# A change to a kernel

A Trainium2 kernel in Tile. Each change is traced through the code before it is run; then its result is given, and at the end why.

## The inputs

From the reference program:

~~~python
D_MODEL = 1024
BATCH = 1
SEQ = 256
DEPTH = 2
GRID_W = 64
CTX_LEN = 256
N_MIXERS = 4
GROUP_W = D_MODEL // N_MIXERS
HEAD_DIM = 64
N_HEADS = GROUP_W // HEAD_DIM
CONV_W = 4
CONV_PAD = (CONV_W // 2, CONV_W - 1 - CONV_W // 2)
LRU_C = 8.0
RWKV_LORA_W = 32
RWKV_LORA_A = 32
RWKV_LORA_G = 64
RWKV_GN_EPS = 64e-5
CHUNK = 64
D_FF = 2816
N_EXPERTS = 8
TOP_K = 2
D_FF_EXPERT = 1408
MOE_BLOCK = 256
N_DENSE = (DEPTH + 1) // 2
N_MOE = DEPTH // 2
EPS = 1e-6
A_COLS = 2 * GROUP_W
B_COLS = 3 * GROUP_W + 2 * RWKV_LORA_W + 2 * RWKV_LORA_A + RWKV_LORA_G
C_COLS = 4 * GROUP_W + 4 * N_HEADS
D_COLS = 4 * GROUP_W + 4 * N_HEADS
OFF_B = A_COLS
OFF_C = OFF_B + B_COLS
OFF_D = OFF_C + C_COLS
IN_COLS = OFF_D + D_COLS
kernel_name = 'hybrid_group_diffusion_trunk'
_first_inputs = setup_inputs
_narrow_inputs = setup_inputs
~~~

The reference program's inputs, by name, type and shape:

~~~text
x: float32 [1, 256, 1024]
c: float32 [1, 1024]
ctx: float32 [1, 256, 1024]
c_ctx: float32 [1024]
mod_w: float32 [2, 1024, 6144]
mod_b: float32 [2, 6144]
norm_mix_g: float32 [2, 1024]
norm_ffn_g: float32 [2, 1024]
w_in: float32 [2, 1024, 3552]
w_out: float32 [2, 1024, 1024]
lru_conv_w: float32 [2, 4, 256]
lru_conv_b: float32 [2, 256]
lru_w_a: float32 [2, 2, 4, 64, 64]
lru_b_a: float32 [2, 2, 256]
lru_w_x: float32 [2, 2, 4, 64, 64]
lru_b_x: float32 [2, 2, 256]
lru_lambda: float32 [2, 2, 256]
rwkv_mu: float32 [2, 2, 960]
rwkv_w_up: float32 [2, 2, 32, 256]
rwkv_w0: float32 [2, 2, 256]
rwkv_a_up: float32 [2, 2, 32, 256]
rwkv_a0: float32 [2, 2, 256]
rwkv_g_up: float32 [2, 64, 256]
rwkv_k_k: float32 [2, 256]
rwkv_k_a: float32 [2, 256]
rwkv_r_k: float32 [2, 256]
rwkv_ln_g: float32 [2, 256]
rwkv_ln_b: float32 [2, 256]
mlstm_i_b: float32 [2, 2, 4]
mlstm_f_b: float32 [2, 2, 4]
mlstm_norm_g: float32 [2, 256]
gdn_conv_w: float32 [2, 4, 768]
gdn_a_log: float32 [2, 2, 4]
gdn_dt_bias: float32 [2, 2, 4]
gdn_norm_g: float32 [2, 256]
ffn_w_gate: float32 [1, 1024, 2816]
ffn_w_up: float32 [1, 1024, 2816]
ffn_w_down: float32 [1, 2816, 1024]
moe_router: float32 [1, 1024, 8]
moe_w_gate: float32 [1, 8, 1024, 1408]
moe_w_up: float32 [1, 8, 1024, 1408]
moe_w_down: float32 [1, 8, 1408, 1024]
final_norm_g: float32 [1024]
~~~

## The kernel

This version passes the check below. Parts that the changes do not touch are left out, as marked.

~~~python
import math
from contextlib import ExitStack
import numpy as np
import concourse.bass as bass
import concourse.tile as tile
from concourse import mybir
from concourse._compat import with_exitstack
F32 = mybir.dt.float32
F32R = mybir.dt.float32r
BF = mybir.dt.bfloat16
I32 = mybir.dt.int32
AF = mybir.ActivationFunctionType
ALU = mybir.AluOpType
AX = mybir.AxisListType
PSUM = bass.MemoryType.PSUM
DRAM = bass.MemoryType.DRAM
P = 128
L = 2
D = 1024
T = 256
G = 256
H = 4
HD = 64
GRID = 64
ROWS = T // GRID
DFF = 2816
NE = 8
DFE = 1408
NFT = DFF // P
NFE = DFE // P
EPS = 1e-6
GN_EPS = 64e-5
HW_ = 0.5 * math.exp(-0.5)
NEG = -1e30
# ... lines 35 to 40 stand in the diff
    rng = lambda a, n: list(range(a, a + n))
    m += rng(OFF_B + 768, 128)
    misc = rng(OFF_B + 896, 64)
    for d in range(2):
        misc += rng(OFF_C + 1024 + (2 + d) * 4, 4)
        misc += rng(OFF_D + 1024 + d * 4, 4)
        misc += rng(OFF_D + 1024 + (2 + d) * 4, 4)
        misc += rng(OFF_C + 1024 + d * 4, 4)
        misc += [-1] * 16
    m += misc
    m += rng(OFF_B, 768)
    m += rng(OFF_D, 1024)
# ... lines 53 to 57 left out
NT_IN = 28
PVN = {}
# ... lines 60 to 69 left out
def _consts():
    cols, off = [], 0
    def add(name, a):
        nonlocal off
        a = np.asarray(a, np.float32).reshape(P, -1)
        CSTN[name] = (off, a.shape[1])
        cols.append(a)
        off += a.shape[1]
    p = np.arange(P)
    q = p % 64
    i = np.arange(64)
    add("ident", np.eye(P))
    add("id2", q[:, None] == i[None])
    add("bones", (p[:, None] // 64 == p[None, :] // 64))
    add("ind2", p[:, None] // 64 == np.arange(2)[None])
# ... lines 85 to 88 left out
    add("id16", np.arange(32)[None, None, :] == 2 * np.arange(16)[None, :, None] + ((p % 32) // 16)[:, None, None])
    t = np.arange(T)
# ... lines 91 to 120 left out
    add("one", np.full((P, 1), 1.0))
    add("half", np.full((P, 1), 0.5))
    return np.concatenate(cols, 1)
CST = _consts()
def _negmasks():
    p = np.arange(P)
    q, i = (p % 64)[:, None], np.arange(64)[None]
    pi, ii = p[:, None], p[None]
    g = np.where(np.stack([q <= i, q >= i], 1), 0.0, NEG)
    m = np.where(np.stack([pi <= ii, pi >= ii], 1), 0.0, NEG)
    return np.concatenate([g.reshape(P, -1), m.reshape(P, -1)], 1).astype(np.float32)
CSTM = _negmasks()
def cat(t, off, ap):
    b = t[:] if not isinstance(t, bass.AP) else t
    return bass.AP(tensor=b.tensor, offset=b.offset + off, ap=[list(b.ap[0])] + [list(a) for a in ap])
# ... lines 136 to 139 left out
def iter_chain(name, first, second):
    for _ in first:
        yield name + "0"
    for _ in second():
        yield name + "1"
class Trunk:
    def __init__(self, ctx, tc, t, dbg=None):
# ... lines 147 to 162 left out
        self.ident = self.k("ident")
        self.bones = self.k("bones")
        self.one = self.k("one")
        self.ind2 = self.k("ind2")
        self.identr = self.cp.tile([P, P], F32R, name="identr")
        nc.scalar.copy(self.identr, self.ident)
# ... lines 169 to 173 left out
    def ph(self, label):
        pass
    def nm(self, b):
        self.n += 1
        return f"{b}_{self.n}"
# ... lines 179 to 184 left out
    def ps(self, i=None, shape=(P, 512)):
        if i is None:
            i = self.turn1 = 1 - self.turn1
        return self.pm.tile(list(shape), F32, name=self.nm("pc"), tag=f"pc{i}", bufs=1)
    def ps2(self, i=None):
        if i is None:
            i = self.turn2 = 1 - self.turn2
        return self.pm.tile([P, 2, 512], F32, name=self.nm("pm"), tag=f"pm{i}", bufs=1)
    def pjt(self, n="pj"):
        return self.pj.tile([P, 512], F32, name=self.nm(n), tag="pj")
    turn1 = turn2 = 0
    def mm(self, out, lhsT, rhs, start=True, stop=True):
        self.nc.tensor.matmul(out, lhsT, rhs, start=start, stop=stop)
# ... lines 198 to 200 left out
    def wsplit(self, src, k, n, tag="w"):
        nc = self.nc
        w = self.w32p.tile([P, self.WMAX[0]], F32, name=self.nm("w"), tag="w32", bufs=self.WB[0])
        hi = self.wp.tile([P, self.WMAX[1]], F32R, name=self.nm("whi"), tag="whi", bufs=self.WB[1])
        lo = self.wp.tile([P, self.WMAX[1]], F32R, name=self.nm("wlo"), tag="wlo", bufs=self.WB[1])
        w, hi, lo = w[:, 0:k * n], hi[:, 0:k * n], lo[:, 0:k * n]
        nc.sync.dma_start(w.rearrange("p (k n) -> p k n", k=k), src)
        nc.scalar.copy(hi, w)
        nc.vector.tensor_sub(lo, w, hi.bitcast(F32))
        return hi.rearrange("p (k n) -> p k n", k=k), lo.rearrange("p (k n) -> p k n", k=k)
# ... lines 211 to 214 left out
    def mm3(self, out, wh, wl, xh, xl, first, last):
        self.mm(out, wh, xh, start=first, stop=False)
        self.mm(out, wh, xl, start=False, stop=False)
        self.mm(out, wl, xh, start=False, stop=last)
# ... lines 219 to 231 left out
    def mod_block(self, l, j, wide=False):
        self.ph(f'mod{l}')
        nc = self.nc
        ps = self.pjt()
        for k in range(8):
            n = 4 if wide else 2
            for q in range(4 // n):
                if wide:
                    w = self.wk.tile([P, 1024], F32, name=self.nm("mw"), tag="mw", bufs=16)
                else:
                    w = self.w32p.tile([P, self.WMAX[0]], F32, name=self.nm("mw"), tag="w32", bufs=self.WB[0])
# ... lines 243 to 249 left out
        sb = self.w32p.tile([P, self.WMAX[0]], F32, name=self.nm("msb"), tag="w32", bufs=self.WB[0])[:, 0:256]
        nc.vector.tensor_copy(sb, ps[:, 0:256])
        tp = self.pjt()
        for q in range(2):
            nc.tensor.transpose(tp[:, 128 * q:128 * q + 128], sb[:, 128 * q:128 * q + 128], self.ident)
        m = self.modt[l]
        out = cat(m, 8 * j * 2, [[2, 2], [4, 4], [1, 2]])
        src = cat(tp, 0, [[128, 2], [32, 4], [1, 2]])
        o, _ = PVN["modb"]
        b = cat(self.pvt[l], o + 8 * j, [[1, 2], [2, 4], [0, 2]])
        nc.vector.tensor_tensor(out, src, b, op=ALU.add)
# ... lines 261 to 266 left out
        ps = self.ps(side)
# ... lines 268 to 270 left out
    def rsqrt_tiny(self, src, n, scale, eps, side=0, wide=()):
        nc = self.nc
        x, y, w, xh = (self.sm((P, 16), f"rq{i}{side}", 1)[:, 0:n] for i in range(4))
        nc.vector.tensor_scalar(x, src, scale, eps, op0=ALU.mult, op1=ALU.add)
        nc.vector.tensor_scalar(xh, x, -0.5, None, op0=ALU.mult)
        nc.vector.tensor_scalar(y.bitcast(I32), x.bitcast(I32), 1, None, op0=ALU.logical_shift_right)
        nc.vector.tensor_scalar(y.bitcast(I32), y.bitcast(I32), -1, 0x5F3759DF, op0=ALU.mult, op1=ALU.add)
        for it in range(3):
            nc.vector.tensor_tensor(w, y, y, op=ALU.mult)
            nc.vector.tensor_tensor(w, w, xh, op=ALU.mult)
            if wide and it == 2:
                for i, o in enumerate(wide):
# ... lines 283 to 287 left out
    def parts(self, x, n):
        h, lo = self.sm((P, n), "pth", 2, F32R), self.sm((P, n), "ptl", 2, F32R)
# ... lines 290 to 292 left out
    def col_bcast(self, out, parts, j):
        for i, x in enumerate(parts):
            self.mm(out, cat(x, j, [[0, out.shape[0]]]), self.identr, i == 0, i == 1)
    def stat_add(self, k, lo):
        nc = self.nc
        x = self.xT[:, k, lo:512]
        if k == 0:
            self.nacc = self.wk.tile([P, 512], F32, name=self.nm("nacc"), tag="nacc", bufs=1)
            nc.scalar.activation(self.nacc[:, lo:512], x, AF.Square)
            return
        sq = self.wk.tile([P, 512], F32, name=self.nm("nsq"), tag="nsq", bufs=2)
        nc.scalar.activation(sq[:, lo:512], x, AF.Square)
        nc.vector.tensor_tensor(self.nacc[:, lo:512], self.nacc[:, lo:512], sq[:, lo:512], op=ALU.add)
    def rms_rows(self, lo):
        ps = self.ps()
        n = (512 - lo) // 128
        for b in range(n):
            self.mm(ps[:, b:b + 1], self.nacc[:, lo + 128 * b:lo + 128 * b + 128], self.one)
        rn = self.parts(self.rsqrt_tiny(ps[:, 0:n], n, 1.0 / D, EPS), n)
        ps = self.ps()
# ... lines 313 to 315 left out
    def norm(self, l, gname, isc, ish, lo, rs, h32=None):
# ... lines 317 to 319 left out
        for s in range(lo // 256, 2):
            gas[s] = self.sm((P, 8), "nga", 2)
            nc.vector.scalar_tensor_tensor(gas[s], self.modv(l, isc, s), 1.0, self.pv(l, gname, 0, 8),
                                           op0=ALU.add, op1=ALU.mult)
        for k in range(8):
            t = self.wk.tile([P, 512], F32, name=self.nm("nt"), tag="nt", bufs=3)
            nc.vector.tensor_tensor(t[:, lo:512], self.xT[:, k, lo:512], rs[:, lo:512], op=ALU.mult)
            for s in range(lo // 256, 2):
                o = t[:, 256 * s:256 * s + 256]
                ga, sh = gas[s][:, k:k + 1], self.modc(l, ish, s, k)
                if s == 0 and k % 2:
                    nc.vector.tensor_scalar(o, o, ga, sh, op0=ALU.mult, op1=ALU.add)
                else:
                    nc.scalar.activation(o if h32 is None else h32[:, k], o, AF.Identity, scale=ga, bias=sh)
            if h32 is None:
                nc.scalar.copy(self.hh[:, k, lo:512], t[:, lo:512])
                nc.vector.tensor_sub(self.hl[:, k, lo:512], t[:, lo:512], self.hh[:, k, lo:512].bitcast(F32))
    def inproj(self, l, tiles, evac, lat_only=()):
        if sorted(tiles[0:4]) == list(range(4)):
            pss = [self.pjt() for _ in range(2)] + [self.ps(), self.ps()]
            for k in range(8):
                wh, wl = self.wsplit(self.t["w_in0"][l, :, k], 4, P)
                for i in range(4):
                    tl, lo = tiles[i], 256 if i in lat_only else 0
                    self.mm3(pss[i][:, lo:512], wh[:, tl], wl[:, tl], self.hh[:, k, lo:512], self.hl[:, k, lo:512],
# ... lines 345 to 350 left out
        for i, tl in enumerate(tiles):
            if tl < 4:
                continue
            ps = self.pjt()
            lo = 256 if i in lat_only else 0
            for k in range(8):
                if k % 4 == 0:
                    wh, wl = self.wsplit(self.t["w_in"][l, tl - 4, :, k:k + 4], 4, P)
                self.mm3(ps[:, lo:512], wh[:, k % 4], wl[:, k % 4], self.hh[:, k, lo:512], self.hl[:, k, lo:512],
# ... lines 360 to 409 left out
        A.update(c0=c0, w0h=w0h, a0h=a0h, bah=bah, bxh=bxh, ka2=ka2, ka1=ka1, ngh=ngh, gnh=gnh, msb=msb,
                 csc=csc, sp2=sp2)
# ... lines 412 to 435 left out
        return self.wk.tile(list(shape), F32, name=self.nm(tag), tag=tag, bufs=1)
# ... lines 437 to 444 left out
    def cz(self, tag, bufs=2):
        return self.wk.tile([P, 2, 2, 64], F32, name=self.nm(tag), tag=tag, bufs=bufs)
    def sm(self, shape, tag, bufs, dt=F32):
        return self.sp.tile(list(shape), dt, name=self.nm(tag), tag=tag, bufs=bufs)
# ... lines 449 to 461 left out
    def head_sums(self, sq, ps, off=0):
# ... lines 463 to 483 left out
    def gates(self, s, src, carry, res):
# ... lines 485 to 545 left out
        tp = self.ps(1)
# ... lines 547 to 564 left out
        res.update(ro=rows[0], e4=rows[1], cg=cg, cm=cm, mfin=mfin)
        yield
    def inverse(self, lane, regs, qv, off):
# ... lines 568 to 590 left out
        pg = [v8(pgt[:, d]) for d in range(2)]
# ... lines 592 to 631 left out
    def rwkv(self, l, s, sh, state, skip, new):
# ... lines 633 to 648 left out
        ps = self.ps(0)
# ... lines 650 to 678 left out
        nc.vector.tensor_tensor(t8(Dp), t8(S), cat(S, 31, [[513, 2], [64, 8], [0, 64]]), op=ALU.subtract)
        Ep = a4("d")
        nc.scalar.activation(cat(Ep, 1, [[519, 2], [65, 8], [1, 64]]), t8(Dp), AF.Exp, scale=-HW_)
        nc.scalar.activation(cat(Ep, 0, [[584, 2], [65, 8]]), midc, AF.Exp, scale=HW_)
# ... lines 683 to 704 left out
        nc.vector.scalar_tensor_tensor(v2(be), v2(tha), 1.0, cat(kkn, 0, [[0, 2], [1, 512]]), op0=ALU.add, op1=ALU.mult)
# ... lines 706 to 737 left out
        of = b2("b").rearrange("p (d i b) -> p d i b", d=2, i=8)
# ... lines 739 to 754 left out
        for d in range(2):
            pg = self.ps2(0)
# ... lines 757 to 780 left out
        pp = self.ps2(0)
# ... lines 782 to 787 left out
        pp = self.ps2(0)
# ... lines 789 to 800 left out
        if skip:
            pg = self.ps(0)
# ... lines 803 to 810 left out
        else:
            RG = []
            for d in range(2):
                RG.append(a4("bf"[d]).rearrange("p (i a b) -> p i a b", i=8, a=2))
                pg = self.ps2(0)
# ... lines 816 to 833 left out
        for _ in inv:
            yield
        X = self.x64["r"]
# ... lines 837 to 846 left out
        sm = self.cz
# ... lines 848 to 894 left out
        ps = self.ps(0)
# ... lines 896 to 917 left out
        ps = self.ps(0)
        self.head_bcast(ps, rn[0])
        nc.vector.tensor_tensor(ysum, ysum, ps, op=ALU.mult)
# ... lines 921 to 926 left out
        nc.vector.tensor_tensor(v2(bon), v2(pb), sh(2), op=ALU.mult)
# ... lines 928 to 931 left out
    def gdn(self, l, s, u, gt, state, skip, new):
# ... lines 933 to 941 left out
        src = (1, 0)[:nq]
# ... lines 943 to 970 left out
        pg = self.ps2(1)
# ... lines 972 to 980 left out
        pd = self.ps2(1)
        dt = a4("c")
        col = lambda a, c, d, hp: cg[:, a, 4 * c + 2 * d + hp:4 * c + 2 * d + hp + 1]
# ... lines 984 to 992 left out
        at = t8(a4("d"))
        nc.vector.tensor_tensor(at, bd(ks[0]), t8(dt), op=ALU.mult)
# ... lines 995 to 1010 left out
        gate = None if skip else u(3)
# ... lines 1012 to 1050 left out
        for _ in inv:
            yield
        X = self.x64["g"]
# ... lines 1054 to 1056 left out
        sm = self.cz
# ... lines 1058 to 1106 left out
        nc.scalar.activation(v2(tg), gate, AF.Tanh, scale=0.5)
        nc.vector.scalar_tensor_tensor(v2(tg), v2(tg), 1.0, gate, op0=ALU.add, op1=ALU.mult)
# ... lines 1109 to 1113 left out
        ps = self.ps(1)
# ... lines 1115 to 1126 left out
    def yout(self, s, j, t):
# ... lines 1128 to 1132 left out
        hh, hl = self.hh[:, j:j + 2, sl], self.hl[:, j:j + 2, sl]
        self.nc.scalar.copy(hh, t)
        self.nc.vector.tensor_sub(hl, t, hh.bitcast(F32))
    def mlstm(self, l, s, p, gt, lane, state, skip, new):
# ... lines 1137 to 1140 left out
        PS = lambda: self.ps2(side)[:, 0]
# ... lines 1142 to 1150 left out
        for src, dst in ((k, kt), (v, v1[:, :, :, 0:64])):
            tp = PS()
# ... lines 1153 to 1171 left out
        S = f4(b2("e")) if lane == "r" else self.wk.tile([P, 2, 2, 66], F32, name=self.nm("ms"), tag="ms", bufs=1)
# ... lines 1173 to 1199 left out
        for par in range(2):
# ... lines 1201 to 1208 left out
            pd = self.ps2(side)
# ... lines 1210 to 1249 left out
        nc.vector.tensor_reduce(ss, v8(sq), axis=AX.X, op=ALU.add)
# ... lines 1251 to 1258 left out
        tp = PS()
# ... lines 1260 to 1271 left out
    def rglru(self, l, s, p, state, skip, new):
# ... lines 1273 to 1277 left out
        for d in range(2):
            pp = self.ps2(1)
# ... lines 1280 to 1295 left out
        nc.vector.scalar_tensor_tensor(v2(TI), v2(TI), 1.0, cat(u, 0, [[0, 2], [1, 512]]), op0=ALU.add, op1=ALU.mult)
# ... lines 1297 to 1308 left out
        hs = [self.r2(c) for c in ("mc", "md")]
        for d in range(2):
            hf = self.cp.tile([P, 2], F32, name=self.nm("lst"), tag=f"lst{d}", bufs=1) if s == 0 else None
            for j in range(2):
                c, o = slice(256 * j, 256 * j + 256), slice(512 * d + 256 * j, 512 * d + 256 * j + 256)
                rv = (lambda a: cat(a, T - 1, [[-1, T]])) if d else (lambda a: a)
                nc.vector.tensor_tensor_scan(rv(hs[d][:, c]), rv(TA[:, o]), rv(TI[:, o]),
                                             0.0 if s == 0 else state[d][:, j:j + 1], op0=ALU.mult, op1=ALU.add)
                if s == 0:
                    e = 256 * j + (0 if d else T - 1)
                    nc.vector.tensor_copy(hf[:, j:j + 1], hs[d][:, e:e + 1])
            new.append(hf)
        yield
        if not skip:
            g2 = self.r2("ma")
            g2v = v2(g2)
            gate = p(1)
            nc.scalar.activation(g2v, gate, AF.Square)
            nc.vector.tensor_scalar(g2, g2, 0.044715, 1.0, op0=ALU.mult, op1=ALU.add)
            nc.vector.tensor_tensor(g2v, g2v, gate, op=ALU.mult)
            nc.scalar.activation(g2, g2, AF.Tanh, scale=math.sqrt(2.0 / math.pi))
            nc.vector.scalar_tensor_tensor(g2v, g2v, 1.0, gate, op0=ALU.add, op1=ALU.mult)
            nc.vector.tensor_tensor(hs[0], hs[0], hs[1], op=ALU.add)
            nc.vector.scalar_tensor_tensor(g2v, g2v, 0.5, v2(hs[0]), op0=ALU.mult, op1=ALU.mult)
            self.yout(s, 0, g2v)
            yield
    def mixers(self, l, xsrc, xdst):
# ... lines 1336 to 1344 left out
        pd = self.dr.tile([P, NT_IN, 2 * T], F32, name=f"pd{l}")
        def pieces(lane, t0, s):
            have = {}
            def piece(i):
                if i not in have:
                    t = have[i] = self.wk.tile([P, 2, T], F32, name=self.nm("pp"), tag=f"pp{lane}", bufs=self.NPP[lane])
                    j, c = t0 + 2 * i, slice(256 * s, 256 * s + 256)
                    if j == 6:
                        nc.sync.dma_start(t[:, 0], pd[:, j, c])
                        if not (last and s == 0):
                            nc.sync.dma_start(t[0:64, 1], pd[0:64, j + 1, c])
                    else:
                        nc.sync.dma_start(t, pd[:, j:j + 2, c])
                return have[i]
            return piece
        def start(name, unit, t0, *a0):
            st = []
            def run(s, lane):
# ... lines 1363 to 1365 left out
                for _ in unit(l, s, pieces(lane, t0, s), *a0[s], *a, st if s else None, last and s == 0, [] if s else st):
                    yield f"{name}{l}{s}"
                if s:
                    self.left.discard(name)
            for s in range(2):
                lane = self.LATE[l] if s and name == "mlstm" else self.LANE[name]
                self.lanes[lane].append(run(s, lane))
        def project(name, t0, tiles, ev1, lat_only):
            def ev(i, ps):
# ... lines 1375 to 1388 left out
                nc.sync.dma_start(pd[r, t0 + j, lo:512], o[r, lo:512])
            yield from self.inproj(l, [self.WTILE[i] for i in tiles], ev,
                                   [i for i, t in enumerate(tiles) if t - t0 in lat_only and t - t0 != 7] if last else ())
# ... lines 1392 to 1410 left out
        def ev_ml(s, j, o, x):
            if s == 1:
                x, o = self.colmaj(x), o.rearrange("p (c r) -> p c r", r=ROWS)
            nc.scalar.mul(o, x, HD ** -0.5 if j in (2, 3) else 1.0)
# ... lines 1415 to 1419 left out
        def gates():
            raw = self.graw
            for _ in self.gates(0, raw[:, 0:256], None, gts[0]):
                yield f"gates{l}"
            for _ in self.gates(1, raw[:, 256:512], gts[0]["mfin"], gts[1]):
                yield f"gates{l}"
        def proj():
            units = dict(rwkv=(0, [7, 6, 0, 1, 2, 3, 4, 5], ev_rwkv, (0, 1, 7), self.rwkv, ((), ())),
                         gdn=(8, list(range(8, 16)), by_stream(ev_gdn), (0, 1, 6, 7), self.gdn, ((gts[0],), (gts[1],))),
                         mlstm=(16, list(range(16, 24)), by_stream(ev_ml), (0, 1, 6, 7), self.mlstm, ((gts[0],), (gts[1],))),
                         lru=(24, list(range(24, 28)), ev_lru, (2, 3), self.rglru, ((), ())))
            for name in self.ORDER[l]:
                t0, tiles, ev, skip, unit, args = units[name]
                yield from project(name, t0, tiles, ev, skip)
                if name == "rwkv":
                    self.lanes[self.LANE["gates"]].append(gates())
# ... lines 1436 to 1445 left out
        self.spilled, self.left, self.early = set(), {"lru", "rwkv", "mlstm", "gdn"}, []
        part, full = None, len(self.fill[l])
        while self.going or filling or any(self.lanes):
            if self.going:
                self.ph(f"inp{l}")
                self.going = next(pr, "end") != "end"
            pace = next((p for e, p in self.PACE[l] if n < e), self.PACE[l][-1][1])
            n += 1
            credit[3] += pace[3]
            while filling and credit[3] >= 1:
                self.ph(f"modx{l}")
                filling = next(md, "end") != "end"
                credit[3] -= 1
            if part is None and not self.going and len(self.fill[l]) < full - 1 and len(self.left) <= self.PART[l]:
                self.early = [k for i, m in enumerate(("lru", "rwkv", "gdn", "mlstm")) if m not in self.left for k in (2 * i, 2 * i + 1)]
                part = self.outproj_part(l, self.early, xsrc, xdst)
            if part is not None:
                self.ph(f"outp{l}")
                next(part, None)
            for i, q in enumerate(self.lanes):
                credit[i] = min(credit[i], 0) if not q else credit[i] + pace[i]
                while credit[i] >= 1:
                    credit[i] -= 1
                    while q:
                        self.ph(self.lab.get(id(q[0]), "mix"))
                        r = next(q[0], "end")
# ... lines 1472 to 1475 left out
        for _ in part or ():
            pass
# ... lines 1478 to 1486 left out
    WTILE = [T_RKV + i for i in range(6)] + [T_WA, T_MISC] + list(range(8, 28))
    def fetch_y(self, ks, lo):
        nc = self.nc
        for k in ks:
            for q in range(lo // 256, 2):
                if (k - k % 2, q) in self.spilled:
# ... lines 1493 to 1495 left out
                    nc.scalar.copy(self.hh[:, k, sl], t)
                    nc.vector.tensor_sub(self.hl[:, k, sl], t, self.hh[:, k, sl].bitcast(F32))
    def outproj_sum(self, l, m, ks, lo):
        ps = self.pjt()
        i = 0
        while i < len(ks):
            n = next(n for n in (4, 2) if ks[i:i + n] == list(range(ks[i], ks[i] + n)))
            wh, wl = self.wsplit(self.t["w_out"][l, m, :, ks[i]:ks[i] + n], n, P)
            for q in range(n):
                k = ks[i + q]
                self.mm3(ps[:, lo:512], wh[:, q], wl[:, q], self.hh[:, k, lo:512], self.hl[:, k, lo:512],
# ... lines 1507 to 1509 left out
    def outproj_part(self, l, ks, src, dst):
# ... lines 1511 to 1514 left out
        for m in range(8):
            x = self.st2()
            nc.sync.dma_start(x[:, lo:512], src[:, m, lo:512])
# ... lines 1518 to 1533 left out
    def ffn(self, l):
# ... lines 1535 to 1538 left out
        for g in range(NFT // 2):
            if g % 2 == 0:
                pg = [self.ps(), self.ps()] + [self.pjt("pf") for _ in range(2)]
            else:
                pg = [p[:, i] for p in (self.ps2(), self.ps2()) for i in range(2)]
            for k in range(8):
                wh, wl = self.wsplit(self.t["ffn_gu"][g, :, k], 4, P)
                for i in range(4):
                    self.mm3(pg[i], wh[:, i], wl[:, i], self.hh[:, k], self.hl[:, k], k == 0, k == 7)
            for i in range(2):
                f = 2 * g + i
                a = self.wk.tile([P, 512], F32, name=self.nm("fg"), tag="fg", bufs=2)
                nc.scalar.activation(a, pg[2 * i], AF.Silu)
                nc.vector.tensor_tensor(a, a, pg[2 * i + 1], op=ALU.mult)
                nc.scalar.copy(fh[:, f], a)
                nc.vector.tensor_sub(fl[:, f], a, fh[:, f].bitcast(F32))
        for m in range(8):
            ps = self.pjt()
            for f0 in range(0, NFT, 4):
                n = min(4, NFT - f0)
                wh, wl = self.wsplit(self.t["ffn_d"][0, m, :, f0:f0 + n], n, P)
                for k in range(n):
                    f = f0 + k
                    self.mm3(ps, wh[:, k], wl[:, k], fh[:, f], fl[:, f], f == 0, f == NFT - 1)
            self.resid(l, 5, self.xT[:, m], m, ps, 0)
            self.stat_add(m, 0)
    def moe_route(self, h32):
        self.ph('route')
        nc = self.nc
        mp = self.mp
        self.ones_ = cat(self.one, 0, [[0, P]])
        one = lambda n, sh, dt=F32: mp.tile(list(sh), dt, name=n, tag=n, bufs=1)
        mc, ro = self.mcst, self.router
        mk = lambda n: mc[:, MCN[n][0]:MCN[n][0] + MCN[n][1]]
        self.mk = mk
# ... lines 1574 to 1576 left out
        lt = one("lgt", (8, 256))
        nc.vector.tensor_copy(lt, pl[0:8, 0:256])
        pt = self.ps()
        for b in range(2):
            self.mm(pt[:, 8 * b:8 * b + 8], lt[:, 128 * b:128 * b + 128], self.ident[0:8, 0:8])
        lg = one("lg", (P, 2, 8))
        nc.vector.tensor_copy(lg, pt[:, 0:16].rearrange("p (b e) -> p b e", b=2))
        mx = one("mx", (P, 2, 8))
        for b in range(2):
            nc.vector.max(mx[:, b], lg[:, b])
        gt, eq = one("cgt", (P, 2, 8, 8)), one("ceq", (P, 2, 8, 8))
        oth = lg.unsqueeze(2).to_broadcast([P, 2, 8, 8])
        own = lg.unsqueeze(3).to_broadcast([P, 2, 8, 8])
        nc.vector.tensor_tensor(gt, oth, own, op=ALU.is_gt)
        nc.vector.tensor_tensor(eq, oth, own, op=ALU.is_equal)
        tri = mk("tri8").rearrange("p (a b) -> p a b", a=8).unsqueeze(1).to_broadcast([P, 2, 8, 8])
        nc.vector.tensor_tensor(eq, eq, tri, op=ALU.mult)
        nc.vector.tensor_tensor(gt, gt, eq, op=ALU.add)
        rank = one("rank", (P, 2, 8))
        nc.vector.tensor_reduce(rank, gt, axis=AX.X, op=ALU.add)
        s1, s2 = one("s1", (P, 2, 8)), one("s2", (P, 2, 8))
        nc.vector.tensor_scalar(s1, rank, 0.0, None, op0=ALU.is_equal)
        nc.vector.tensor_scalar(s2, rank, 1.0, None, op0=ALU.is_equal)
        w = one("gw", (P, 2, 2))
        nc.vector.tensor_tensor(w[:, :, 1:2], mx[:, :, 1:2], mx[:, :, 0:1], op=ALU.subtract)
        nc.scalar.activation(w[:, :, 1:2], w[:, :, 1:2], AF.Exp)
        nc.vector.tensor_scalar(w[:, :, 0:1], w[:, :, 1:2], 1.0, None, op0=ALU.add)
        nc.vector.reciprocal(w[:, :, 0:1], w[:, :, 0:1])
        nc.vector.tensor_tensor(w[:, :, 1:2], w[:, :, 1:2], w[:, :, 0:1], op=ALU.mult)
        gate, sm = one("gate", (P, 2, 8)), one("selm", (P, 2, 8))
        self.gate = gate
        nc.vector.tensor_tensor(sm, s1, s2, op=ALU.add)
        for b in range(2):
            nc.vector.tensor_scalar(s1[:, b], s1[:, b], w[:, b, 0:1], None, op0=ALU.mult)
            nc.vector.scalar_tensor_tensor(gate[:, b], s2[:, b], w[:, b, 1:2], s1[:, b], op0=ALU.mult, op1=ALU.add)
        pp = self.ps()
# ... lines 1613 to 1629 stand in the diff
                tp = self.ps()
                for k in range(4):
                    nc.tensor.transpose(tp[:, 128 * k:128 * k + 128], h32[:, 4 * q + k, 128 * b:128 * b + 128], self.ident)
                o = slice(512 * q, 512 * q + 512)
# ... lines 1634 to 1667 stand in the diff
                oht[e] = T_("oht", (P, 256), 4, F32R)
                ps = self.ps()
                for b in range(2):
                    nc.tensor.transpose(ps[:, 128 * b:128 * b + 128], oh[:, b, i].bitcast(F32), self.ident)
# ... lines 1672 to 1687 stand in the diff
            tp = self.ps()
            for k in range(n):
                nc.tensor.transpose(tp[:, 128 * k:128 * k + 128], hs[:, 128 * k:128 * k + 128], self.ident)
            v = tp[:, 0:128 * n].rearrange("p (a b) -> p a b", a=n)
# ... lines 1692 to 1702 stand in the diff
                n = 4 if c < 2 else 3
                pg = self.ps2()
                for j in range(2):
# ... lines 1706 to 1712 stand in the diff
                        turn(*late, hth, htl)
                hs = T_("hs", (P, 512), 2)[:, 0:128 * n]
                nc.scalar.activation(hs, pg[:, 0, 0:128 * n], AF.Silu)
                nc.vector.tensor_tensor(hs, hs, pg[:, 1, 0:128 * n], op=ALU.mult)
# ... lines 1717 to 1729 stand in the diff
                        turn(*late, hth, htl)
                        late = None
                    next(more, None)
                    if k0 == 0:
# ... lines 1734 to 1741 stand in the diff
    def final(self):
        nc = self.nc
        self.ph("final")
        fg = self.cp.tile([P, 8], F32, name="fing")
        nc.sync.dma_start(fg, self.t["fin_g"])
        for k in range(8):
            self.stat_add(k, 256)
        rs = self.rms_rows(256)
        y = self.wk.tile([P, 8, 256], F32, name="fy")
        for k in range(8):
            nc.vector.scalar_tensor_tensor(y[:, k], self.xT[:, k, 256:512], fg[:, k:k + 1], rs[:, 256:512],
                                           op0=ALU.mult, op1=ALU.mult)
            if k % 2:
                nc.sync.dma_start(self.t["out"][:, k - 1:k + 1], y[:, k - 1:k + 1])
    WMAX, WB = (512, 512), (3, 2)
    def scope(self, **names):
        es = ExitStack()
        for k, b in names.items():
            setattr(self, k, es.enter_context(self.tc.tile_pool(name=self.nm(k), bufs=b,
                                                                side="right" if k in ("xp", "w32p") else "left")))
        return es
    def run(self, stop=None):
# ... lines 1764 to 1767 left out
        self.hh = hp.tile([P, 8, 512], F32R, name="hh")
        self.hl = hp.tile([P, 8, 512], F32R, name="hl")
        wps = self.scope(wp=1)
        self.w32p = self.wp
        self.identb = self.cp.tile([P, P], BF, name="identb")
        nc.vector.tensor_copy(self.identb, self.ident)
        self.gmaskb = self.cp.tile([P, 2, 64], BF, name="gmaskb")
        self.mmaskb = self.cp.tile([P, 2, 128], BF, name="mmaskb")
        xs = self.scope(xp=1)
# ... lines 1777 to 1783 left out
        for j in range(2):
            for _ in self.mod_block(0, j, True):
                pass
# ... lines 1787 to 1793 left out
        xs.close()
        xsrc = self.t["x_t"]
        for l in range(L):
# ... lines 1797 to 1803 left out
            if stop == ("y", l):
# ... lines 1805 to 1809 left out
                for q, r in ((0, 0), (1, 1), (2, 2), (3, 3), (4, 6), (5, 7), (6, 4), (7, 5)):
                    nc.vector.tensor_add(t[:, r, o:512], self.hh[:, q, o:512].bitcast(F32), self.hl[:, q, o:512].bitcast(F32))
# ... lines 1812 to 1816 left out
            xs = self.scope(xp=1)
            lo = 0 if l < L - 1 else 256
            self.xT = self.xp.tile([P, 8, 512 - lo], F32, name=f"xT{l + 1}")
            if lo:
                self.xT = cat(self.xT, -lo, [[512 - lo, 8], [1, 512]])
                h32 = self.xp.tile([P, 8, 256], F32, name="h32")
                ws = self.scope(w32p=1)
                big = self.w32p
                self.mcst = big.tile([P, MCST.shape[1]], F32, name="mcst")
                nc.sync.dma_start(self.mcst, self.t["mcst"])
                self.router = big.tile([P, 8, 8], F32, name="router")
                nc.sync.dma_start(self.router, self.t["router"])
                self.w32p = self.wp
# ... lines 1830 to 1834 left out
            if l < L - 1:
# ... lines 1836 to 1839 left out
                if stop == ("x", l):
                    nc.sync.dma_start(self.t["out"], self.xT)
                    es.close()
                    xs.close()
                    wps.close()
                    hold.close()
                    return
                rs = self.rms_rows(0)
                self.norm(l + 1, "nmg", 1, 0, 0, rs)
                es.close()
                xs.close()
        self.norm(L - 1, "nfg", 4, 3, 256, rs, h32)
        es.close()
        wps.close()
        mps = self.scope(mp=1)
        es = self.scope(wk=1)
        self.moe_route(h32)
# ... lines 1857 to 1866 stand in the diff
        self.final()
        es.close()
        ws.close()
        xs.close()
        hold.close()
MCN = {}
def _mconsts():
# ... lines 1874 to 1879 stand in the diff
        off += a.shape[1]
        cols.append(a)
    return np.concatenate(cols, 1)
MCST = _mconsts()
def _layout(i):
    f = lambda n: np.asarray(i[n], np.float32)
    tl = lambda a: a.reshape(-1, P).T
    o = {}
    x = np.stack([f("ctx")[0], f("x")[0]])
    o["x_t"] = x.transpose(2, 0, 1).reshape(8, P, 512).transpose(1, 0, 2)
    cv = np.stack([f("c_ctx"), f("c")[0]], -1)
# ... lines 1891 to 1940 left out
    for d in range(2):
        for g, n in enumerate(("lru_w_a", "lru_w_x")):
# ... lines 1943 to 1956 left out
    mg = mg.reshape(NE, 2, 2, 4, P, DFE)
    o["moe_gu"] = mg[..., 0:1024].reshape(NE, 2, 2, 4, P, 2, 512).transpose(0, 5, 1, 2, 4, 3, 6)
    o["moe_gv"] = mg[..., 1024:].transpose(0, 1, 2, 4, 3, 5)
    o["moe_d"] = f("moe_w_down")[0].reshape(NE, NFE, P, 2, 512).transpose(0, 3, 2, 1, 4)
# ... lines 1961 to 1981 left out
~~~

## The check

Each version is built for the chip and then run in the instruction-level simulator with its race detector on. The run must end, and the outputs must be finite and agree with the reference within bounds. A version can fail by a data race, a semaphore race, a deadlock, NaN or inf, wrong values, a read of memory that it has not written, or a refusal by the build. The simulator fills memory that was never written with NaN and refuses most reads of bytes that still belong to an earlier tile. Tile gives a tile its slot at its first write; tiles of one tag take their slots in the order in which the code first writes them, while other ready work may be reordered; a deadlock over slots is found when the kernel is built.

## Change 1, to the kernel above

~~~diff
--- before.py
+++ after.py
@@ -35,6 +35,8 @@
 OFF_B = 512
 OFF_C = OFF_B + 960
 OFF_D = OFF_C + 1040
+FULL = 5
+SLOTS = ((0, 1), (2, 5), (3, 6), (4, 7))
 SCRATCH = 1024
 def _colmap():
     m = []
@@ -1613,17 +1615,37 @@
         self.mm(pp[:, 0:8], mk("ustrict"), sm[:, 0])
         self.mm(pp[:, 8:16], mk("ustrict"), sm[:, 1], True, False)
         self.mm(pp[:, 8:16], self.ones_, sm[:, 0], False, True)
-        pos = one("pos", (P, 2, 8))
-        nc.vector.tensor_copy(pos, pp[:, 0:16].rearrange("p (b e) -> p b e", b=2))
-        self.pos, self.selm = pos, sm
         pc = self.ps()
         self.mm(pc[:, 0:8], self.ones_, sm[:, 0], True, False)
         self.mm(pc[:, 0:8], self.ones_, sm[:, 1], False, True)
-        big = one("big", (P, 1))
-        nc.vector.tensor_reduce(big, pc[:, 0:8], axis=AX.X, op=ALU.max)
-        bigi = one("bigi", (P, 1), mybir.dt.int32)
+        nat, slot = one("nat", (P, 4, 8)), one("slot", (P, 4, 8))
+        slotg = one("slotg", (P, 2, 8))
+        nc.vector.tensor_copy(nat[:, 2], pc[:, 0:8])
+        nc.vector.tensor_copy(nat[:, 3], mk("iota")[:, 0:8])
+        nc.vector.scalar_tensor_tensor(nat[:, 0:2], pp[:, 0:16].rearrange("p (b e) -> p b e", b=2), 1.0, sm,
+                                       op0=ALU.add, op1=ALU.mult)
+        cd = one("cd", (P, 8))
+        nc.vector.scalar_tensor_tensor(cd, nat[:, 2], 8.0, nat[:, 3], op0=ALU.mult, op1=ALU.subtract)
+        c7, m7 = one("c7", (P, 7, 7)), one("m7", (P, 7, 7))
+        nc.vector.tensor_tensor(c7, cat(cd, 1, [[0, 7], [1, 7]]), cat(cd, 1, [[1, 7], [0, 7]]), op=ALU.is_gt)
+        crank = one("crank", (P, 7))
+        nc.vector.tensor_reduce(crank, c7, axis=AX.X, op=ALU.add)
+        nc.vector.tensor_tensor(m7, cat(crank, 0, [[0, 7], [1, 7]]), cat(nat, 24, [[1, 7], [0, 7]]), op=ALU.is_equal)
+        def by_slot(out, x, n):
+            w7 = one("w7", (P, 4, 7, 7))[:, 0:n]
+            nc.vector.tensor_tensor(w7, cat(x, 1, [[8, n], [0, 7], [1, 7]]), cat(m7, 0, [[0, n], [7, 7], [1, 7]]), op=ALU.mult)
+            nc.vector.tensor_reduce(out[:, :, 1:8], w7, axis=AX.X, op=ALU.add)
+            nc.vector.tensor_copy(out[:, :, 0:1], x[:, :, 0:1])
+        by_slot(slot, nat, 4)
+        sid = one("sid", (P, 8), I32)
+        nc.vector.tensor_copy(sid, slot[:, 3])
+        by_slot(slotg, gate, 2)
+        over, big, bigi = one("over", (P, 8)), one("big", (P, 1)), one("bigi", (P, 1), I32)
+        nc.vector.tensor_tensor(over, slot[:, 2], mk("room"), op=ALU.subtract)
+        nc.vector.tensor_reduce(big, over, axis=AX.X, op=ALU.max)
+        nc.vector.tensor_scalar(big, big, 0.0, None, op0=ALU.max)
         nc.vector.tensor_copy(bigi, big)
-        self.big = bigi
+        self.nat, self.slot, self.slotg, self.sid, self.crank, self.big = nat, slot, slotg, sid, crank, bigi
         th, tl = (cat(self.hl, 2048 * i, [[1024, 2], [1, 1024]]) for i in range(2))
         for b in range(2):
             for q in range(2):
@@ -1634,34 +1656,68 @@
                 nc.scalar.copy(th[:, b, o], tp)
                 nc.vector.tensor_sub(tl[:, b, o], tp, th[:, b, o].bitcast(F32))
         self.tokh, self.tokl = th, tl
-    def moe_block(self, off):
+    def moe_rest(self):
+        nc = self.nc
+        one = lambda n, sh: self.mp.tile(list(sh), F32, name=n, tag=n, bufs=1)
+        left, room = one("slot", (P, 4, 8))[:, 0:2], one("cd", (P, 8))
+        nc.vector.memset(room[:, 0:1], 128.0)
+        nc.vector.tensor_scalar(room[:, 1:8], self.crank, float(FULL - 1), 64.0, op0=ALU.is_lt, op1=ALU.mult)
+        nc.vector.tensor_scalar(room[:, 1:8], room[:, 1:8], 64.0, None, op0=ALU.add)
+        nc.vector.tensor_tensor(left, self.nat[:, 0:2], cat(room, 0, [[0, 2], [1, 8]]), op=ALU.subtract)
+        for off in (0, 128):
+            self.moe_block(list(range(NE)), [False] * NE, left, self.gate, off)
+    def moe_main(self):
+        ids = [0]
+        for s in range(1, NE):
+            ids.append(self.nc.values_load(self.sid[0:1, s:s + 1], engines=[mybir.EngineType.SP], min_val=0, max_val=NE - 1))
+        order = [s for p in SLOTS for s in p]
+        self.moe_block([ids[s] for s in order], [s >= FULL for s in order],
+                       *([t[:, 0:2, s] for s in order] for t in (self.slot, self.slotg)), 0)
+    def moe_block(self, ids, small, place, gate, off):
         self.ph(f"moe{off}")
         nc = self.nc
         mp = self.mp
         T_ = lambda n, sh, bufs, dt=F32: mp.tile(list(sh), dt, name=self.nm(n), tag=n, bufs=bufs)
-        iota = self.mk("iota")
+        col = lambda t, b, e: t[e][:, b:b + 1] if isinstance(t, list) else t[:, b, e:e + 1]
+        iota, iota2 = self.mk("iota1"), self.mk("iota2")
         if off:
             io = T_("ceq", (P, 128), 1)
             nc.vector.tensor_scalar(io, iota, float(off), None, op0=ALU.add)
             iota = io
         gs, oht, ys = {}, {}, {}
+        def weights(name, e, *i):
+            e = ids[e]
+            t = self.t[name]
+            if isinstance(e, int):
+                return t[(e,) + i]
+            return t[(bass.ds(e, 1),) + i].rearrange("a p k n -> (a p) k n")
         def gather(p):
+            half = small[2 * p + 1]
             oh = T_("oh", (P, 2, 2, 128), 1, F32R)
             for b in range(2):
                 for i in range(2):
                     e = 2 * p + i
-                    nc.vector.tensor_scalar(oh[:, b, i], iota, self.pos[:, b, e:e + 1], self.selm[:, b, e:e + 1],
-                                            op0=ALU.is_equal, op1=ALU.mult)
+                    nc.vector.tensor_scalar(oh[:, b, i], iota2 if small[e] else iota, col(place, b, e), None, op0=ALU.is_equal)
             xh, xl = T_("xgh", (P, 8, 256), 1, F32R), T_("xgl", (P, 8, 256), 1, F32R)
-            x[:] = xh, xl
+            xs = T_("xgs", (P, 8, 64), 1) if half else None
+            x[:] = xh, xl, xs
+            n = 192 if half else 256
             for k in range(8):
                 ps = self.ps()
-                for i, tk in enumerate((self.tokh, self.tokl)):
+                ohc = lambda b, o, n: cat(oh, 256 * b + o, [[1, n]])
+                tk = lambda i, b: (self.tokh, self.tokl)[i][:, b, 128 * k:128 * k + 128]
+                for b in range(2):
+                    self.mm(ps[:, 0:n], tk(0, b), ohc(b, 0, n), b == 0, b == 1 and not half)
+                if half:
                     for b in range(2):
-                        self.mm(ps[:, 256 * i:256 * i + 256], tk[:, b, 128 * k:128 * k + 128],
-                                oh[:, b].rearrange("p a c -> p (a c)"), b == 0, b == 1)
-                nc.scalar.copy(xh[:, k], ps[:, 0:256])
-                nc.scalar.copy(xl[:, k], ps[:, 256:512])
+                        self.mm(ps[:, 128:192], tk(1, b), ohc(b, 128, 64), False, b == 1)
+                m = 128 if half else 256
+                for b in range(2):
+                    self.mm(ps[:, 256:256 + m], tk(1, b), ohc(b, 0, m), b == 0, b == 1)
+                nc.scalar.copy(xh[:, k, 0:m], ps[:, 0:m])
+                nc.scalar.copy(xl[:, k, 0:m], ps[:, 256:256 + m])
+                if half:
+                    nc.vector.tensor_copy(xs[:, k], ps[:, 128:192])
                 yield
             for i in range(2):
                 e = 2 * p + i
@@ -1672,16 +1728,20 @@
                 nc.scalar.copy(oht[e], ps[:, 0:256])
                 ps = self.ps()
                 for b in range(2):
-                    self.mm(ps[:, 0:1], oh[:, b, i].bitcast(F32), self.gate[:, b, e:e + 1], b == 0, b == 1)
+                    self.mm(ps[:, 0:1], oh[:, b, i].bitcast(F32), col(gate, b, e), b == 0, b == 1)
                 gs[e] = T_("gs", (P, 1), 4)
                 nc.vector.tensor_copy(gs[e], ps[:, 0:1])
         def back(p):
             for m in range(8):
                 ps = self.ps()
-                for i in range(2):
+                n = 0
+                for i in ((0, 1), (1, 0))[m % 2]:
+                    e = 2 * p + i
+                    r = slice(64 * (m // 4), 64 * (m // 4) + 64) if small[e] else slice(0, P)
+                    c = 128 * (m % 4 if small[e] else m)
                     for q in range(2):
-                        self.mm(ps[:, 0:256], ys[2 * p + i][q][:, 128 * m:128 * m + 128], oht[2 * p + i],
-                                i + q == 0, i + q == 2)
+                        self.mm(ps[:, 0:256], ys[e][q][r, c:c + 128], oht[e][r], n == 0, n == 3)
+                        n += 1
                 nc.vector.scalar_tensor_tensor(self.xT[:, m, 256:512], ps[:, 0:256], self.modc(L - 1, 5, 1, m),
                                                self.xT[:, m, 256:512], op0=ALU.mult, op1=ALU.add)
         def turn(c, n, hs, hth, htl):
@@ -1692,11 +1752,8 @@
             h = slice(4 * c, 4 * c + n)
             nc.scalar.copy(hth[:, h], v)
             nc.vector.tensor_sub(htl[:, h], v, hth[:, h].bitcast(F32))
-        x = []
-        for _ in gather(0):
-            pass
-        for e in range(NE):
-            xh, xl = (t[:, :, 128 * (e % 2):128 * (e % 2) + 128] for t in x)
+        def large(e, more):
+            xh, xl = (t[:, :, 128 * (e % 2):128 * (e % 2) + 128] for t in x[0:2])
             hth, htl = T_("hth", (P, NFE, 128), 1, F32R), T_("htl", (P, NFE, 128), 1, F32R)
             late = None
             for c in range(3):
@@ -1706,7 +1763,7 @@
                     o = pg[:, j, 0:128 * n]
                     for k in range(8):
                         if k % 4 == 0:
-                            w = self.t["moe_gu"][e, c, j, k // 4] if c < 2 else self.t["moe_gv"][e, j, k // 4]
+                            w = weights("moe_gu", e, c, j, k // 4) if c < 2 else weights("moe_gv", e, j, k // 4)
                             wh, wl = self.wsplit(w, 4, 128 * n)
                         self.mm3(o, xh[:, k], xl[:, k], wh[:, k % 4], wl[:, k % 4], k == 0, k == 7)
                     if late and j == 0:
@@ -1717,13 +1774,10 @@
                 late = (c, n, hs)
                 if c == 1 and e % 2 == 0 and e:
                     back(e // 2 - 1)
-            more = gather(e // 2 + 1) if e % 2 and e < NE - 1 else iter(())
-            yh, yl = (cat(self.hh, 2048 * (e % 2) + 1024 * q, [[1, 1024]]) for q in range(2))
-            ys[e] = yh, yl
             po = [self.pjt("pd") for _ in range(2)]
             for k0, n in ((0, 4), (4, 4), (8, 3)):
                 for c in range(2):
-                    wh, wl = self.wsplit(self.t["moe_d"][e, c, :, k0:k0 + n], n, 512)
+                    wh, wl = self.wsplit(weights("moe_d", e, c, slice(0, P), slice(k0, k0 + n)), n, 512)
                     for k in range(n):
                         self.mm3(po[c], hth[:, k0 + k], htl[:, k0 + k], wh[:, k], wl[:, k], k0 + k == 0, k0 + k == NFE - 1)
                     if late:
@@ -1734,8 +1788,68 @@
                         next(more, None)
             for c in range(2):
                 oc, o = slice(512 * c, 512 * c + 512), po[c]
-                nc.scalar.mul(yh[:, oc], o, gs[e])
-                nc.vector.scalar_tensor_tensor(yl[:, oc], o, gs[e], yh[:, oc].bitcast(F32), op0=ALU.mult, op1=ALU.subtract)
+                nc.scalar.mul(ys[e][0][:, oc], o, gs[e])
+                nc.vector.scalar_tensor_tensor(ys[e][1][:, oc], o, gs[e], ys[e][0][:, oc].bitcast(F32), op0=ALU.mult, op1=ALU.subtract)
+        def chunk(src, k, n):
+            w = self.w32p.tile([P, self.WMAX[0]], F32, name=self.nm("w"), tag="w32", bufs=self.WB[0])
+            w = w[:, 0:k * n].rearrange("p (k n) -> p k n", k=k)
+            nc.sync.dma_start(w, src)
+            return w
+        def little(e, more):
+            xs = x[2]
+            H_ = [slice(0, 64), slice(64, 128)]
+            ht = T_("hts", (P, NFE, 64), 1)
+            def gated(pg, n):
+                hs = T_("hs", (P, 512), 2)[:, 0:n]
+                nc.scalar.activation(hs, pg[:, 0, 0:n], AF.Silu)
+                nc.vector.tensor_tensor(hs, hs, pg[:, 1, 0:n], op=ALU.mult)
+                return hs
+            pg = self.ps2()
+            for j in range(2):
+                for kq in range(2):
+                    w = [chunk(weights("moe_gu", e, c, j, kq), 4, 512) for c in range(2)]
+                    for k in range(4):
+                        for h in range(2):
+                            self.mm(pg[H_[h], j], xs[:, 4 * kq + k], w[h][:, k], kq + k == 0, kq == 1 and k == 3)
+            hs0 = gated(pg, 512)
+            pg = self.ps2()
+            for j in range(2):
+                for kq in range(2):
+                    w = chunk(weights("moe_gv", e, j, kq), 4, 384)
+                    for k in range(4):
+                        for h in range(2):
+                            self.mm(pg[H_[h], j, 0:192], xs[:, 4 * kq + k], w[:, k, 192 * h:192 * h + 192], kq + k == 0,
+                                    kq == 1 and k == 3)
+                if j == 0:
+                    tp = self.ps()
+                    for k in range(4):
+                        nc.tensor.transpose(tp[:, 128 * k:128 * k + 128], hs0[:, 128 * k:128 * k + 128], self.ident)
+                    nc.scalar.copy(ht[:, 0:8].rearrange("p (h k) t -> p h k t", h=2),
+                                   tp.rearrange("p (k h t) -> p h k t", k=4, h=2))
+            hs1 = gated(pg, 192)
+            po = self.pjt("pd")
+            for k0, n in ((0, 4), (4, 4), (8, 3)):
+                w = [chunk(weights("moe_d", e, c, slice(0, P), slice(k0, k0 + n)), n, 512) for c in range(2)]
+                for k in range(n):
+                    for h in range(2):
+                        self.mm(po[H_[h]], ht[:, k0 + k], w[h][:, k], k0 + k == 0, k0 + k == NFE - 1)
+                if k0 == 0:
+                    tp = self.ps()
+                    for i, (h, a, n2, r) in enumerate(((0, 0, 128, 0), (0, 128, 64, 0), (1, 0, 64, 64), (1, 64, 128, 0))):
+                        o = 64 * (0, 1, 1, 2)[i]
+                        self.mm(tp[r:r + n2, o:o + 64], hs1[H_[h], a:a + n2], self.ident[H_[h], H_[h]])
+                    nc.scalar.copy(ht[:, 8:11], tp[:, 0:192].rearrange("p (k t) -> p k t", k=3))
+                for _ in range(3):
+                    next(more, None)
+            nc.scalar.mul(ys[e][0][:, 0:512], po, gs[e])
+            nc.vector.scalar_tensor_tensor(ys[e][1][:, 0:512], po, gs[e], ys[e][0][:, 0:512].bitcast(F32), op0=ALU.mult, op1=ALU.subtract)
+        x = []
+        for _ in gather(0):
+            pass
+        for e in range(NE):
+            more = gather(e // 2 + 1) if e % 2 and e < NE - 1 else iter(())
+            ys[e] = [cat(self.hh, 2048 * (e % 2) + 1024 * q, [[1, 1024]]) for q in range(2)]
+            (little if small[e] else large)(e, more)
             for _ in more:
                 pass
         back(NE // 2 - 1)
@@ -1857,10 +1971,10 @@
         es.close()
         self.w32p, self.wp, self.WMAX, self.WB = big, self.mp, (2048, 2048), (6, 3)
         es = self.scope(wk=1)
-        self.moe_block(0)
+        self.moe_main()
         big = nc.values_load(self.big[0:1, 0:1], min_val=0, max_val=256)
-        with tc.If(big > 128):
-            self.moe_block(128)
+        with tc.If(big > 0):
+            self.moe_rest()
         es.close()
         mps.close()
         es = self.scope(wk=1)
@@ -1874,6 +1988,8 @@
     cols, off = [], 0
     p = np.arange(P)
     for name, a in (("ustrict", p[:, None] < p[None]), ("iota", np.repeat(p[None], P, 0)),
+                    ("iota1", np.repeat(p[None] + 1, P, 0)), ("iota2", np.repeat(p[None] % 64 + 1, P, 0)),
+                    ("room", np.repeat(np.where(np.arange(NE) < FULL, 128, 64)[None], P, 0)),
                     ("tri8", np.repeat((np.arange(8)[None] < np.arange(8)[:, None]).reshape(1, 64), P, 0))):
         a = np.asarray(a, np.float32)
         MCN[name] = (off, a.shape[1])
~~~

### Trace

1. The hunks in order.
- Constants `FULL = 5` and `SLOTS`.
- `moe_route`: `pos` and `selm` go. New `mp` tiles are `nat`, `slot`, `slotg`, `cd`, `c7`, `m7`, `crank`, `w7`, `sid` and `over`. `big` becomes the largest overflow.
- `moe_rest` and `moe_main` are new. `moe_block` takes `ids, small, place, gate`, and `weights` slices DRAM by a register.
- `gather`: new tile `xgs`, and three accumulation groups in one `pc` bank.
- `gs` reads `col(gate, b, e)`.
- `back`: row halves for small experts, alternating order, new stop flag.
- The loop body becomes `large`, with `weights(...)` in three hunks.
- `chunk` (tag `w32`) and `little` (fp32 matmuls on partition halves, tag `hts`) are new.
- `run`: `tc.If(big > 0)` calls `moe_rest`.
- Constants `iota1`, `iota2` and `room`.

2. Routing. `nat[:, 0:2]` is `(pos + 1) * sm`, so an unselected token holds 0 and never equals `iota1`, which runs 1..128. `cd = 8*count - id` is distinct per expert. `c7[a,b] = cd[1+b] > cd[1+a]`, so `crank` is the descending rank of experts 1..7. `m7[a,b]` compares `crank[b]` with `nat` offset 24+a, which is row 3 and equals a. `by_slot` then puts the expert of rank a in slot a+1, and slot 0 keeps expert 0. Ranks 0..3 land in slots 1..4 (room 128) and ranks 4..6 in slots 5..7 (room 64), which agrees with `crank is_lt 4` in `moe_rest`. Each `scalar_tensor_tensor` has at most one PSUM input. `pp` and `pc` take the two `pc` tags, and both are read before a third `ps()`.

3. Can a small slot overflow? There are 512 assignments, 64 per expert on average, and the three least loaded of seven probably hold 64 or fewer. If one overflows, `left = nat - room` gives 1.. for the remaining tokens and 0 or less for those already served. In `moe_rest` the new `slot` and `cd` tiles reuse one-buffer tags whose readers are all earlier, so those slots are free.

4. `gather` with `half`, for pairs 1..3 (`order` = 0,1,2,5,3,6,4,7, small at e = 3, 5, 7). The first group writes columns 0:192 with start at b=0. The `tk(1, b)` matmuls add into 128:192 without start, where the bits are set, so `xs` is hi+lo. The third group starts at 256:384 in the same bank. The Trainium skill, page "PSUM — Partial Sum Buffer", states that a first matmul clears the bank's bits but not its data, and both earlier groups have finished by then. The reads 0:128, 256:384 and 128:192 were all written. `large` at even e reads only columns 0:128 of `xh`, and columns 128:256 are read only at e=1, where pair 0 has m=256.

5. Gate and scatter for small e. `iota2` repeats 1..64 twice, so `oh` columns 0..63 equal 64..127, and `oht[e]` and `gs[e]` are valid on both partition halves. `po[H_[h]]` holds output columns 512h..512h+511. In `back`, m=5 gives r=64:128 and c=128, which is output column 640 = 128·5.

6. Row tiles in `back`. At m=0 the order is large (rows 0:128, start) then small (rows 0:64). At m=1 it is small (rows 0:64, start) then large. At m=4 the small rows are 64:128. Each `ps` tile sees at most one half-height row tile, together with full-height matmuls that overlap its rows, and never rows 0:64 together with rows 64:128. Consecutive m use different tags. All four matmuls cover [128, 256], so the accumulation is whole.

7. Gate and up projections in `little`. `pg[H_[h], j]` has 64 output partitions with K=128. h=0 covers quadrants 0-1 and h=1 covers quadrants 2-3 of bank j. These are column tiles, and each start clears only its own quadrants, so the interleaved groups are independent. The same holds for `po[H_[h]]`. The copy into `ht[:, 0:8]` maps `tp` column 128k+64h+t to f-tile 4h+k, which matches chunk c=h holding columns 512h+128k.

8. The four matmuls at `k0 == 0` in `little`, all into one tile `tp = self.ps()`, a [128, 512] fp32 tile that is one bank:
- i=0: `hs1[0:64, 0:128]` and `ident[0:64, 0:64]`, to `tp[0:128, 0:64]`.
- i=1: `hs1[0:64, 128:192]`, to `tp[0:64, 64:128]`.
- i=2: `hs1[64:128, 0:64]` and `ident[64:128, 64:128]`, to `tp[64:128, 64:128]`.
- i=3: `hs1[64:128, 64:192]`, to `tp[0:128, 128:192]`.
The arithmetic is right: tile 8 is columns 1024..1151, tile 9 joins 1152..1215 with 1216..1279, and tile 10 is 1280..1407.

9. Is anything ordering those writes? The page "TensorE: Matmul & The Clock Gate" states that the row position follows the start partition of the operands. So i=0 and i=1 run on the row tile at 0, and i=2 and i=3 on the row tile at 64, and such tiles run concurrently. i=0 and i=3 are both 64×128 tiles, write all four quadrants of the same bank, and come from different row tiles. i=1 and i=3 share quadrants 0-1, and i=0 and i=2 share quadrants 2-3. The PSUM page states that different row tiles may not access one bank at once, that software has to synchronise them, and that disjoint columns of a bank still collide. The four outputs are disjoint regions, so no data dependency joins them. Tile gives two TensorE instructions queue order only, which is not sufficient across row tiles. No printed line waits between i=1 and i=2, and `tp` is a single tile. This is a PSUM bank conflict, first traced at e=3 in `moe_main`, outside any `If`, and again at e=5 and e=7.

10. Slots. `w32` has 6 buffers, and `little` holds two chunks at a time, released by matmuls that need only `xs` or `ht`. `hs` has 2 buffers, taken by `hs0` and `hs1`. `xgs` has one buffer: `gather` for the next pair writes it after the `moe_gv` matmuls have read it. `tp` is copied out before `next(more)` asks for more `pc` tiles. No cycle appears.

11. `back(e // 2 - 1)` stays inside `large` at even e, and every even e is large. It reads `ys` of the previous pair before `ys[e]` is rewritten at the end of `large`. For small e only columns 0:512 are written, and c+128 is at most 512.

12. Space per partition grows by about 2 KiB (`xgs`), 2.75 KiB (`hts`), 1.8 KiB (routing tiles) and 1 KiB (`mcst`). The pool totals are in lines left out, so the sum cannot be formed. The ids are loaded on SP, and both `wsplit` and `chunk` issue on `nc.sync`.

13. Weighing. Routing, indices, written regions and slot reuse close on printed lines. The open fault is step 9: unsynchronised TensorE writes from row tiles 0 and 64 into one bank and quadrant, met on every run at the first small expert. A refusal for space would come earlier but is not shown by the printed lines. The forecast is a PSUM bank conflict reported as a data race.

Verdict before the run: it fails with a data race (chance of passing: 27 in 100).

### Result

The version failed with a data race.

~~~text
PsumBankConflict: PSUM bank conflict (core 0): PE WRITE(pc_2722_15407) and the earlier PE WRITE(pc_2722_15407) both use PSUM bank 2, partitions 0-31, and nothing orders them: the earlier instruction is PE instruction #7875 and engine PE is only synchronized with PE instructions through #7872. PSUM collision: two Tensor Engine matmuls from different row tiles (stationary operands at SBUF partitions 0 and 64, tiling mode 64x128) write the same PSUM bank quadrant (partitions 0-127 and 0-127) without ordering. The PE array runs different row tiles of one tiling mode concurrently; on trn2 this is NRT error 1004 (PSUM_COLLISION) at 4 or more fp32 columns per matmul and silently wrong sums at 1-2 columns.
Prior Instruction I-15408 :  PE Matmult wait:S[DVE_49]>=2282 out=[dt.float32@pc_2722_15407_set:[[512, 128], [1, 64]]] in=[dt.float32@cst_69_set:[[1544, 64], [1, 64]], dt.float32@hs_2718_15391_set:[[512, 64], [1, 128]]] start_tensor_calc=True stop_tensor_calc=True tile_size=(64, 128) tile_position=(0, 0) 
Current Instruction I-15411 :  PE Matmult out=[dt.float32@pc_2722_15407_set+128:[[512, 128], [1, 64]]] in=[dt.float32@cst_69_set+98880:[[1544, 64], [1, 64]], dt.float32@hs_2718_15391_set+32832:[[512, 64], [1, 128]]] start_tensor_calc=True stop_tensor_calc=True tile_size=(64, 128) tile_position=(64, 0)  update:S[PE_49]+=6
  Fil
~~~

## Trying a fix

Step 9 found this fault. Prior I-15408 is i=0 at tile_position (0, 0), writing pc_2722_15407; current I-15411 is i=3 at (64, 0), writing the same tile from +128. A repair must keep all four matmuls of `little` on one row tile.

~~~diff
--- before.py
+++ after.py
@@ -1838,5 +1838,5 @@
                     for i, (h, a, n2, r) in enumerate(((0, 0, 128, 0), (0, 128, 64, 0), (1, 0, 64, 64), (1, 64, 128, 0))):
                         o = 64 * (0, 1, 1, 2)[i]
-                        self.mm(tp[r:r + n2, o:o + 64], hs1[H_[h], a:a + n2], self.ident[H_[h], H_[h]])
+                        self.mm(tp[r:r + n2, o:o + 64], hs1[:, a:a + n2], self.ident[:, H_[h]])
                     nc.scalar.copy(ht[:, 8:11], tp[:, 0:192].rearrange("p (k t) -> p k t", k=3))
                 for _ in range(3):
~~~

Both operands now start at partition 0 and span 128 rows, so no two row tiles meet in `tp`. Columns `H_[h]` of the identity select the same 64 rows of `hs1` and multiply the others by zero; `hs1` is fully written and should be finite. The matmuls with 64 output partitions, i=1 and i=2, are then column tiles, as in `pg`. No space is added. The risk is a hidden later fault, in `back`, the final scatter or the numerical bounds. Chance of passing: 80 in 100.

The patched version passed the check.

The run confirms that the race is gone and no second fault shows; the patched version was not run on a chip. The patch cures the fault, giving up only the overlap of the two row tiles. "A repair must keep all four matmuls of `little` on one row tile" is too strict: one PSUM tile per row tile, or a wait, would also serve.

## Why change 1 failed

Step 9 has the cause right. The rule is from the Trainium skill, page "PSUM — Partial Sum Buffer": different row tiles of one tiling mode must not write one bank and quadrant unsynchronised, whatever the columns. Before the change, the printed matmuls of `moe_block` contracted over all 128 partitions, so no second row tile arose. For row tiles of one tiling mode that page reports error 1004 at four or more fp32 columns per matmul, and these write 64; whether a chip would be harmed by this sequence is not shown.

The trace in hindsight. Step 9 decided it: its pair i=0 and i=3 is the one reported. Its other pairs (i=1 with i=3, i=0 with i=2) mix 64×64 and 64×128 tiles, beyond the one-mode rule that the message states.

False steps:
- Step 1, "three accumulation groups": two matmuls per bank carry start; the 128:192 adds extend the first group. Step 4 repeats the miscount in "third group" and "both earlier groups".
- Step 1, "`weights(...)` in three hunks": `large` calls it three times in two hunks; the third hunk's calls belong to `little`.
- Step 4, "read only at e=1": `moe_rest` also reads 128:256 at e=3, 5, 7, with m=256.
- Step 12, "1.8 KiB": the ten routing tiles total 1620 bytes unpadded, 1.6 KiB.

Step 12 rested on left-out pool totals; the build succeeded, which settles space and slots. That the conflict arose at e=3 is likely; the message does not say. The patched version passed with steps 6 and 7 unchanged, the half-height rows in `back` and the column tiles in `little`.

To carry over. When a change adds matmuls whose operands are partition slices with different start partitions, list each matmul's row position, tile size, output bank and quadrants. Two row tiles of one tiling mode writing the same bank and quadrant are reported as a PSUM bank conflict even on disjoint columns, unless a wait or an explicit drain orders them.
